# A change to a kernel

A Trainium2 kernel in raw Bass. Each change is traced through the code before it is run; then its result is given, and at the end why.

## The inputs

From the reference program:

~~~python
D_MODEL = 1024
BATCH = 1
SEQ = 512
DEPTH = 2
N_CONV_LAYERS = DEPTH // 2
N_ATTN_LAYERS = DEPTH - N_CONV_LAYERS
CONV_WIDTH = 3
HEAD_DIM = 64
N_HEADS = D_MODEL // HEAD_DIM
BRANCHES = ((128, 1), (512, 4), (2048, 16))
N_BRANCHES = len(BRANCHES)
Q_WIDTH = N_BRANCHES * N_HEADS * HEAD_DIM
D_FF = -(-8 * D_MODEL // (3 * 256)) * 256
ROPE_THETA = 10000.0
RMS_EPS = 1e-6
NEG_INF = -1e30
DEPTH_2 = 1
D_MIX = D_MODEL
N_Q_HEADS = 8
N_KV_HEADS = 2
Q_PER_KV = N_Q_HEADS // N_KV_HEADS
D_ATTN = N_Q_HEADS * HEAD_DIM
D_CONV = D_MIX - D_ATTN
CONV_WIDTH_2 = 31
WINDOW = 128
BLOCK = 128
N_BUCKETS = 32
MAX_EXACT = N_BUCKETS // 2
MAX_DISTANCE = 128
D_FF_2 = int(math.ceil(8 * D_MODEL / 3 / 256) * 256)
EPS = 1e-6
D_Q = N_Q_HEADS * HEAD_DIM
D_KV = N_KV_HEADS * HEAD_DIM
D_IN = D_Q + 2 * D_KV + 2 * D_CONV
_drawn_inputs = setup_inputs
def setup_inputs(seed=0):
    out = dict(first_inputs(seed))
    for name, value in second_inputs(seed + 1).items():
        if name != "x":
            out[name + "_2"] = value
    return out
def setup_inputs(seed=0):
    import zlib
    import numpy as np
    out = dict(_drawn_inputs(seed))
    spreads = {}
    factors = {'ffn_post_g_2': 3.055, 'conv_dw_b_2': 3.68, 'conv_ln_b_2': 7.568, 'attn_sinks_2': 8.0}
    for name, (base, spread) in spreads.items():
        noise = np.random.default_rng([zlib.crc32(name.encode()), seed]).standard_normal(out[name].shape)
        drawn = base * np.exp(spread * noise) if base else spread * noise
        out[name] = __import__('jax').numpy.asarray(drawn.astype(out[name].dtype))
    for name, factor in factors.items():
        out[name] = (out[name] * factor).astype(out[name].dtype)
    return out
~~~

## The kernel

This version passes the check below. Parts that the changes do not touch are left out, as marked.

~~~python
import itertools
import math
from contextlib import ExitStack
import numpy as np
import concourse.bass as bass
from concourse import mybir
F32 = mybir.dt.float32
F32R = mybir.dt.float32r
BF16 = mybir.dt.bfloat16
I32 = mybir.dt.int32
ACT = mybir.ActivationFunctionType
ALU = mybir.AluOpType
AX = mybir.AxisListType
P = 128
S = 512
# ... lines 16 to 18 left out
FC = D_FF // P
HD = 64
# ... lines 21 to 27 left out
PE_BLOCK = CB - 1
# ... lines 29 to 32 left out
GROUP = 9
# ... lines 34 to 36 left out
PIECES = [(0, 1), (1, 2), (2, 4), (4, 6), (6, 8)]
# ... lines 38 to 42 left out
QKV = DOWN_A + FC // 2
# ... lines 44 to 54 left out
EV_GROUP = 8
EV_CONV, EV_FFN_A = 0, 12
EV_QKV = EV_FFN_A + FC
# ... lines 58 to 67 left out
CDB = CDW + TAPS2 * CB
LNG = CDB + CB
# ... lines 70 to 72 left out
POST_GAIN = [None, G_MIX_POST, G_FFN_POST, G_MIX_POST + KC, G_FFN_POST + KC, G2_MIX_POST, G2_FFN_POST]
LAST_ROWS = [None, FFN_A - 1, QKV - 1, FFN_B - 1, IN2 - 1, FFN_C - 1, UNITS - 1]
KEPT = [(), (1, 2, 3), (1, 2, 3), (), (1, 2, 3), ()]
# ... lines 76 to 87 left out
HALVES = [slice(0, S // 2), slice(S // 2, S)]
PLAIN = 4
Q = S
QB11, QT1, QT3, QT2, QB22, QB21, QT4 = range(7)
RAW_OF = {QB11: 0, QT4: 1, QB22: 2, QB21: 3}
# ... lines 93 to 115 left out
class SelfOrder:
    def __init__(self, eng, sem):
        self.eng, self.sem, self.n, self.i, self.per = eng, sem, 0, None, 0
    def mark(self, ins):
        ins.then_inc(self.sem, 1)
        self.n += 1
# ... lines 122 to 124 left out
    def wait(self, back=0):
        self.eng.wait_ge(self.sem, self.value(back))
    def link(self, ins):
        self.mark(ins)
        self.wait()
    def enter(self, i, per):
        self.i, self.per, self.start = i, per, self.n
    def leave(self, turns):
        assert self.n - self.start == self.per, (self.n - self.start, self.per)
        self.i = None
# ... lines 135 to 143 stand in the diff
def interleaved(units, chunks):
    done = 0
    for n, (pair, names) in enumerate(GROUP_STEPS):
        for name in names:
            yield "step", pair, name
        upto = units * chunks * (n + 1) // len(GROUP_STEPS)
# ... lines 150 to 167 left out
def program(nc, x_t, pos, w_all, par, par2, masks, ident_c, zr_c, rel, onehot, skew, h_save, out_t):
    ctx = ExitStack()
    with ctx:
        cursor = [-(-nc.sbuf_base // 32) * 32]
        def sb(name, shape, dt=F32, at=None):
            size = int(np.prod(shape[1:])) * (2 if dt == BF16 else 4)
            if at is None:
                at = cursor[0]
                cursor[0] += -(-size // 32) * 32
            assert at + size <= nc.sbuf_usable_end, (name, at + size)
            return nc.alloc_sbuf_tensor_at(name, shape, dt, offset=at)
        def sem(name):
            return ctx.enter_context(nc.semaphore(name))
# ... lines 181 to 217 left out
        tail = region + 3 * K16
        u1 = sb("u1", [P, 2, S + 2], at=tail)
        cg = sb("cg", [P, 2, S], at=tail + 4160)
        cv = sb("cv", [P, 2, S], at=tail + 4160 + 4096)
        o_t = sb("o_t", [P, KC, S], at=region)
        qk = sb("qk", [P, 12, S], at=tail)
# ... lines 224 to 230 stand in the diff
        v2 = sb("v2", [P, 4, P], at=tail + 8192 + 2048)
        u2_at = tail + 8192 + 4096
        u2 = sb("u2", [P, CB, S + 32], at=u2_at)
        c2_at = u2_at + CB * (S + 32) * 4
        c2 = sb("c2", [P, CB, S], at=c2_at)
        bias2 = sb("bias2", [P, 8, 256], at=c2_at + CB * S * 4)
        par2_s = sb("par2_s", [P, P2COLS], at=c2_at + CB * S * 4 + 8192)
        sq = sb("sq", [P, KC, S], at=region + K16)
        work_at = cursor[0]
# ... lines 240 to 242 left out
        sin_t = sb("sin_t", [P, S])
        par_s = sb("par_s", [P, PCOLS])
        mask_b = sb("mask_b", [P, 3 * P], BF16)
        ident = sb("ident", [P, P])
        ident_b = sb("ident_b", [P, P], BF16)
        zr = sb("zr", [P, P + 3])
# ... lines 249 to 255 stand in the diff
        pt = sb("pt", [P, 2, 256], at=5 * S * 4 + work_at)
# ... lines 257 to 266 stand in the diff
        PADDED = TAPS2 - 1 + S
        u_hi = sb("u_hi", [P, PADDED], F32R, at=region + K16 + 4 * S * 4)
        u_lo = sb("u_lo", [P, PADDED], F32R, at=region + 2 * K16 + 4 * S * 4)
        rel_s = sb("rel_s", [P, 8], at=region)
        onehot_s = sb("onehot_s", [P, 384], at=region + 64)
        erow = sb("erow", [P, 384], at=region + 2048)
# ... lines 273 to 276 left out
        bank = [ctx.enter_context(nc.psum_tensor(f"bank{i}", [P, S], F32)) for i in range(8)]
# ... lines 278 to 281 left out
        evac = sem("evac")
# ... lines 283 to 346 left out
        at_exp = sem("at_exp")
        at_perm = sem("at_perm")
        at_diff = sem("at_diff")
        at_c0 = sem("at_c0")
        at_cm = sem("at_cm")
        at_scaled = sem("at_scaled")
# ... lines 353 to 359 stand in the diff
        b_row = sem("b_row")
        b_rowcopied = sem("b_rowcopied")
        b_scores = sem("b_scores")
        b_logits = sem("b_logits")
        b_negmax = sem("b_negmax")
# ... lines 365 to 396 left out
        dve_order = sem("dve_order")
        block = ctx.enter_context(nc.Block())
        PRE_GAIN = [G_MIX_PRE, G_FFN_PRE, None, G_FFN_PRE + KC, G2_MIX_PRE, G2_FFN_PRE]
        def parts_of(u):
            if not QKV <= u < ATT_OUT:
                return [(slice(0, UNIT), None)]
            lam = (u - QKV) % GROUP
            col = G_MIX_PRE + KC if lam < 6 and lam % 2 == 0 else G_KV
            if lam < 7:
                return [(slice(256 * k, 256 * k + 256), gain(col + k)) for k in range(KC)]
            half = KC // 2
            return [(slice(512 * k, 512 * k + 512), gain(col + half * (lam - 7) + k)) for k in range(half)]
# ... lines 409 to 423 left out
        def _(sp):
            for n in range(len(PIECES)):
# ... lines 426 to 428 left out
                if n >= 2:
                    first, last = PIECES[n]
                    sp.dma_start(h[:, first:last, :], x_t[first:last].rearrange("m p s -> p m s")).then_inc(first_x[n], 16)
            sp.dma_start(ident[:], ident_c).then_inc(tables_loaded, 16)
            sp.dma_start(zr[:], zr_c).then_inc(tables_loaded, 16)
            sp.dma_start(mask_f[:], masks).then_inc(tables_loaded, 16)
            sp.dma_start(pos_i[:], pos.to_broadcast([P, S])).then_inc(tables_loaded, 16)
# ... lines 436 to 441 left out
            for n, (hf, first, last) in enumerate(END_PARTS):
                sp.wait_ge(end_ready, n + 1)
                sp.dma_start(out_t[first:last, :, HALVES[hf]].rearrange("m p s -> p m s"),
                             h[:, first:last, HALVES[hf]]).then_inc(out_written, 16)
            sp.wait_ge(out_written, 16 * len(END_PARTS))
        @block.gpsimd
        def _(pool):
# ... lines 449 to 451 left out
            for n in range(8):
                pool.wait_ge(unit_done, CONV_IN + 4 + n)
                pool.dma_start(skew[n:n + 1], erow[n:n + 1, :].unsqueeze(1).to_broadcast([1, P, 384])).then_inc(skew_written, 16)
# ... lines 455 to 462 left out
        def _(act):
# ... lines 464 to 476 left out
            def round_parts(u, parts, last):
                for part, g in parts:
                    ins = nc.scalar.activation(w_hi[slot(u)][:, part], w_raw[u % 2][:, part], ACT.Copy,
                                               scale=1.0 if g is None else g)
# ... lines 481 to 490 left out
            def post_norm(t):
                for i, m in enumerate(Y_ORDER[t]):
# ... lines 493 to 500 left out
                    if t == 3:
                        dst = y_sq[:, i, :]
                    else:
                        dst = work[:, ACC if i == 0 else 1 + i % 2, :]
# ... lines 505 to 517 left out
            def pre_norm_hi(t, m, c=slice(0, S)):
                scale = 1.0 if PRE_GAIN[t] is None else gain(PRE_GAIN[t] + m)
# ... lines 520 to 545 left out
            def ffn(fi, t, u0, ev):
# ... lines 547 to 549 left out
                def forms():
                    act.wait_ge(unit_done, u0 + 2)
                    for n, (src, dst) in enumerate(((1, FS2), (2, FS3), (0, FS1), (3, FS4))):
                        act.wait_ge(x_formed, 4 * fi + (2, 3, 3, 4)[n])
                        nc.scalar.activation(form_hi[dst][:], x_sum[src][:], ACT.Copy,
                                             scale=-1.0 if dst == FS2 else 1.0).then_inc(form_rounded, 1)
                def round_quarter(l, q, i=None):
                    p, f = (u0 + l) % 2, l % 2
                    src = w_sum[f][:, quarter(q)] if q in (QT1, QT3, QT2) else w_raw[p][:, quarter(RAW_OF[q])]
# ... lines 559 to 606 left out
                for pair in range(2):
                    act.wait_ge(evac, ev + 2 * pair + 1)
# ... lines 609 to 638 left out
            def ff_round(fi, c):
                act.wait_ge(ff_made, 11 * fi + c + 1)
                nc.scalar.activation(ring_hi[ring_of(c)][:].rearrange("p a s -> p (a s)"), ff[:, c, :],
                                     ACT.Copy).then_inc(ffhi_done, 1)
# ... lines 643 to 655 left out
            for n, (first, last) in enumerate(PIECES[:2]):
                act.dma_start(h[:, first:last, :],
                              x_t[first:last].rearrange("m p s -> p m s")).then_inc(first_x[n], 16)
# ... lines 659 to 664 left out
            for n, (first, last) in enumerate(PIECES):
                act.wait_ge(first_landed[n], 16 if n == 0 else 32)
                for p in range(2):
# ... lines 668 to 672 left out
                    ins = nc.scalar.activation(w_hi[p][:, piece(n)], w_raw[p][:, piece(n)], ACT.Copy)
# ... lines 674 to 679 left out
                for m in range(first, last):
# ... lines 681 to 684 left out
            for l in range(12):
                if l == 5:
                    for n, dst in enumerate((sin_t, cos_t)):
                        act.wait_ge(angle_ready, n + 1)
                        nc.scalar.activation(dst[:], (work[:, 4, :], work[:, 5, :])[n], ACT.Sin).then_inc(trig_done, 1)
                    nc.scalar.preload_act_table_set("natural_log_exp_and_others")
                if l % 3 == 2:
                    for m in range(2):
                        b = 2 * (l // 3) + m
                        act.wait_ge(mixf_ready, b + 1)
                        nc.scalar.activation(mix_hi[:, b, :], cg[:, m, :], ACT.Copy).then_inc(mixhi_done, 1)
# ... lines 696 to 708 left out
            def attend(group, pair, name):
                def cnt(per, n):
                    return pair_count(group, pair, per, n)
                if name[0] == "S":
                    for it, a in itertools.product(SCORED[name], range(2)):
                        act.wait_ge(at_negmax, cnt(16, 2 * it + a + 1))
# ... lines 715 to 733 stand in the diff
                    for j in range(4):
                        at = 64 * (j % 2) + 32 * half
                        act.dma_start(qk[at:at + 32, j // 2::2, :],
                                      qk_next[32 * j:32 * j + 32, half::2, :]).then_inc(qk_moved, 16)
            for lam in range(2, GROUP - 2):
                round_unit(QKV + lam + 2)
# ... lines 740 to 751 left out
            def mix_hi_block(b):
                act.wait_ge(at_out, 2 * b + 3)
                nc.scalar.activation(mix_hi[:, b, :], o_t[:, b, :], ACT.Copy).then_inc(mixhi_done, 1)
# ... lines 755 to 759 left out
            for n, (pair, names) in enumerate(GROUP_STEPS):
                for name in names:
                    attend(3, pair, name)
# ... lines 763 to 769 left out
                if fill and fill[0] == 0 and fill[2]:
# ... lines 771 to 775 left out
                    nc.scalar.activation(part[:, m, :], bank[2 + m % 2][:], ACT.Copy).then_inc(fill_saved, 1)
# ... lines 777 to 789 left out
            for l in range(7):
                if l in (1, 3):
                    for m in range(2):
                        act.wait_ge(evac, EV_IN2 + l + 1)
# ... lines 794 to 796 left out
                if l == 4:
                    act.wait_ge(gated, 1)
                    nc.scalar.activation(u_hi[:], u2[:, PE_BLOCK, 0:PADDED],
                                         ACT.Copy).then_inc(uhi_done, 1)
                    nc.scalar.preload_act_table_set("natural_log_exp_and_others")
            def exponentials(t):
# ... lines 803 to 805 left out
                for hh in range(8):
                    nc.scalar.activation(x[:, hh, lo:256], x[:, hh, lo:256], ACT.Exp, scale=-1.0,
                                         bias=nm2s[t % 2][:, hh:hh + 1],
                                         accum_out=l2s[t % 2][:, hh:hh + 1]).then_inc(b_exp, 1)
                nc.scalar.activation(es2s[t % 2], es2s[t % 2], ACT.Exp).then_inc(b_exp, 1)
            def tile_hi(t):
                act.wait_ge(b_av, t + 1)
                nc.scalar.activation(mix_hi[:, 0:4, t * P:(t + 1) * P],
                                     bank[6][:].rearrange("p (b c) -> p b c", b=4),
                                     ACT.Copy).then_inc(mixhi_done, 1)
            act.wait_ge(v_turned, 1)
            nc.scalar.activation(v2[:].rearrange("p t c -> p (t c)"), bank[4][:], ACT.Copy).then_inc(v2_ready, 1)
            exponentials(0)
            for t in range(4):
# ... lines 820 to 822 left out
                for hh in range(DVE_HEADS[t], 8):
                    act.wait_ge(b_exp, 9 * t + hh + 1)
                    nc.scalar.activation(x[:, hh, lo:256], x[:, hh, lo:256], ACT.Copy,
                                         scale=rl2[:, hh:hh + 1]).then_inc(b_prob, 1)
                if t:
                    act.wait_ge(b_av, t)
                for n in range(4):
# ... lines 830 to 834 left out
                    elif n == 2 and t == 3:
                        act.wait_ge(unit_done, DIAG2 + 2)
                        nc.scalar.activation(c2[:, PE_BLOCK, :], bank[7][:], ACT.Identity,
                                             bias=par2_s[:, CDB + PE_BLOCK:CDB + PE_BLOCK + 1]).then_inc(pe_conv_taken, 1)
                    if n % 2 == 0:
                        act.wait_ge(b_trans, 2 * t + n // 2 + 1)
                    dst = pt2[:, n, :].rearrange("p (h k) -> p h k", h=2)[:, :, lo:256]
                    nc.scalar.activation(dst, bank[4 + n % 2][:].rearrange("p (h k) -> p h k", h=2)[:, :, lo:256],
                                         ACT.Copy).then_inc(b_ptcopy, 1)
# ... lines 844 to 861 left out
            for b in range(CB):
                act.wait_ge(ln_scaled, b + 1)
                nc.scalar.activation(c2[:, b, :], c2[:, b, :], ACT.Silu, bias=par2_s[:, LNB + b:LNB + b + 1],
                                     scale=par2_s[:, LNG + b:LNG + b + 1]).then_inc(z_done, 1)
# ... lines 866 to 882 left out
            def end_square(hf, m):
                act.wait_ge(end_done, 7 * hf + m + 1)
                if m == 0:
                    dst, src = work[:, ACC, :], bank[0][:]
                else:
# ... lines 888 to 892 left out
                    dst, src = work[:, row, HALVES[half]], bank[m][:, HALVES[hf]]
                nc.scalar.activation(dst, src, ACT.Square).then_inc(end_sq, 1)
            def end_copy(hf, m):
                c = slice(0, S) if m == 0 else HALVES[hf]
                nc.scalar.activation(y[:, m, c], bank[m][:, c], ACT.Copy,
                                     scale=gain(POST_GAIN[6] + m)).then_inc(end_copied, 1)
# ... lines 899 to 914 left out
        def _(dve):
# ... lines 916 to 969 left out
            def post_norm(t):
# ... lines 971 to 975 left out
                def weights_rest(i):
                    if t < 5 and i in pieces:
# ... lines 978 to 980 left out
                        first, last = pieces[i]
# ... lines 982 to 1016 left out
            def residual(t, m, c=slice(0, S)):
                src = bank[m][:, c] if m in KEPT[t] else y[:, m, c]
# ... lines 1019 to 1045 left out
            def ffn(fi, t, u0, ev):
# ... lines 1047 to 1098 left out
                def split_quarters(l, step, i=None):
# ... lines 1100 to 1109 left out
                    src = (raw[:, quarter(0)], w_sum[f][:, cols], raw[:, 2 * Q:4 * Q], raw[:, quarter(RAW_OF[QT4])])[step]
                    v.tensor_tensor(f_lo[f][:, cols], src, f_hi[f][:, cols].bitcast(F32),
                                    ALU.subtract).then_inc(w_split if step == 3 else q_split, 1)
                def out_crossed(l, i=None):
                    n, at = l - PLAIN, 4 * (l % 2)
                    first, mixed, side, crossed = kept[l % 2]
# ... lines 1116 to 1223 left out
            v.tensor_scalar(erow[0:8, :], bank[2][0:8, 0:384], HD ** 0.5, None, ALU.mult).then_inc(b_rowcopied, 1)
# ... lines 1225 to 1227 left out
            v.tensor_copy(ident_b[:], ident[:]).then_inc(casts_ready, 1)
            def rotary_angles():
                order.link(v.tensor_copy(work[:, 3, :], pos_i[:]))
                order.link(v.tensor_scalar(ang[:], work[:, 3, :], gain(INV_FREQ), None, ALU.mult))
                for n in range(2):
                    r = work[:, 4 + n, :]
                    order.link(v.tensor_scalar(turn[:], ang[:], 1.0 / (2 * math.pi), 0.25 * n, ALU.mult, ALU.add))
                    src = ang[:]
                    for part in (TWO_PI_1, TWO_PI_2, TWO_PI_3):
                        order.link(v.scalar_tensor_tensor(r, turn[:], -part, src, ALU.mult, ALU.add))
                        src = r
# ... lines 1239 to 1242 left out
            for l in range(12):
# ... lines 1244 to 1248 left out
                if l % 3 == 0:
                    if l == 0:
                        order.link(v.tensor_tensor(work[:, 2, :], r_pre[:], r_pre[:], ALU.mult))
                    for m in range(2):
                        ins = scaled(work[:, m, :], b[m][:], work[:, 2, :])
                        if m:
                            ins.then_inc(evac, 1)
                        else:
                            order.mark(ins)
                elif l % 3 == 1:
                    dve.wait_ge(evac, l)
                    for m in range(2):
                        ins = scaled(u1[:, m, 2:S + 2], b[m][:], work[:, m, :])
                        if m:
                            ins.then_inc(evac, 1)
                        else:
                            order.mark(ins)
                    dve.wait_ge(evac, l + 1)
                    order.wait()
                    for tap in range(TAPS1):
                        for m in range(2):
                            w = gain(CONVW + tap * KC + 2 * g3 + m)
                            src = u1[:, m, tap:tap + S]
# ... lines 1272 to 1277 left out
                else:
                    if g3:
                        dve.wait_ge(mixhi_done, 2 * g3)
                    for m in range(2):
                        ins = scaled(cg[:, m, :], b[m][:])
                        if m:
                            ins.then_inc(evac, 1)
                        else:
                            order.mark(ins)
                    order.wait()
                    dve.wait_ge(evac, l + 1)
                    for m in range(2):
                        v.tensor_tensor(cg[:, m, :], cg[:, m, :], cv[:, m, :], ALU.mult).then_inc(mixf_ready, 1)
# ... lines 1291 to 1306 left out
            v.tensor_tensor(cos_t[:], cos_t[:], r_pre[:], ALU.mult)
            order.mark(v.tensor_tensor(sin_t[:], sin_t[:], r_pre[:], ALU.mult))
            order.wait()
            v.memset(cm, 0.0).then_inc(at_out, 1)
            def rotate_first(lam, b, group):
                f = 1.0 if lam % 2 else HD ** -0.5
                if group or lam:
                    dve.wait_ge(rope_done, 6 * group + lam)
                v.scalar_tensor_tensor(turned[:, 0, :], b[0][:], f, cos_t[:], ALU.mult, ALU.mult)
                return v.scalar_tensor_tensor(turned[:, 3, :], b[0][:], f, sin_t[:], ALU.mult, ALU.mult)
            def rotate_second(lam, b, group):
                br, is_k = lam // 2, lam % 2
                f = 1.0 if is_k else HD ** -0.5
                dst = [qk_next[:, 4 * br + 2 * is_k + n, :] for n in range(2)]
                if br:
                    dst = [d.rearrange("p (r n) -> p n r", r=4) for d in dst]
                def seen(slot):
                    t_ = turned[:, slot, :]
                    return t_.rearrange("p (n r) -> p n r", r=4) if br else t_
                v.scalar_tensor_tensor(turned[:, 1, :], b[1][:], f, sin_t[:], ALU.mult, ALU.mult)
                v.scalar_tensor_tensor(turned[:, 2, :], b[1][:], f, cos_t[:], ALU.mult, ALU.mult).then_inc(evac, 1)
                dve.wait_ge(evac, EV_QKV + EV_GROUP * group + lam + 1)
# ... lines 1329 to 1337 stand in the diff
                    ins = take_v(0, t, V0_BANKS[t // 2][:, (t % 2) * 256:(t % 2) * 256 + 256])
                ins.then_inc(evac, 1)
            def take_v12(t):
                for br in (1, 2):
                    ins = take_v(br, t, V12_BANKS[t][:, (br - 1) * 256:br * 256])
                ins.then_inc(evac if t == 3 else v12_taken, 1)
            def take_v12_banks(group):
                for t in range(3):
                    dve.wait_ge(v12_bank, 3 * group + t + 1)
                    take_v12(t)
            def attend(group, pair, name):
                def cnt(per, n):
                    return pair_count(group, pair, per, n)
                if name[0] == "S":
                    if name == "S0":
                        dve.wait_ge(at_out, cnt(2, 1))
                    for it, a in itertools.product(SCORED[name], range(2)):
# ... lines 1355 to 1357 left out
                        dve.wait_ge(at_scores, cnt(8, 2 * (it // 2) + a + 1))
                        if it >= 6:
                            dve.wait_ge(at_trans, cnt(16, 2 * (it - 6) + a + 1))
                        v.tensor_tensor_reduce(p_slot(it, a)[:, lo:256], scores_of(it, a, lo),
                                               mask_b[:, m0:m0 + 256 - lo], -1.0,
                                               -NEG if it < 4 else nm0r[:, n:n + 1], ALU.add, ALU.min,
                                               (nm0 if it < 4 else nm)[:, n:n + 1]).then_inc(at_negmax, 1)
                    if pair == 0 and name == "S1":
                        take_v12(3)
                    if name == "S7":
# ... lines 1368 to 1374 stand in the diff
                    k = ITEM_ORDER[it]
                    lo = P if it == 0 else 0
                    for a in range(2):
                        dve.wait_ge(at_trans, cnt(16, 2 * k + a + 1))
                        if k:
                            dve.wait_ge(at_av, cnt(16, 2 * (k - 1) + a + 1))
                        if it < 4:
                            c = (256 - lo) // P
                            src = bank[4 + a][:, lo:256].rearrange("p (c i r) -> p c r i", c=c, r=4)
                            dst = pt[:, a, lo:256].rearrange("p (c r i) -> p c r i", c=c, r=4)
                            if c == 1:
                                v.tensor_copy(dst[:, 0], src[:, 0]).then_inc(at_ptcopy, 1)
                            else:
                                v.tensor_copy(dst, src).then_inc(at_ptcopy, 1)
                        else:
                            v.tensor_copy(pt[:, a, :], bank[4 + a][:, 0:256]).then_inc(at_ptcopy, 1)
                elif name == "FACTOR":
                    dve.wait_ge(at_c0, cnt(1, 1))
                    for j in range(4):
                        rows = slice(32 * j, 32 * j + 32)
                        dst = cm[rows, :].rearrange("p (r j a) -> p r j a", r=4, j=4)[:, :, j, :]
# ... lines 1396 to 1402 stand in the diff
                        for a in range(2):
# ... lines 1404 to 1418 stand in the diff
                if lam < 6:
                    rotate_first(lam, banks_of(lam), 0)
                    rotate_second(lam, banks_of(lam), 0)
                elif lam == 6:
                    v.tensor_copy(r_col[:], bank[2][:, 0:8]).then_inc(rcol_ready, 1)
# ... lines 1424 to 1432 stand in the diff
                    rest_unit(QKV + GROUP)
            for g in range(1, 4):
                u0 = QKV + GROUP * g
                if g > 1:
                    rest_unit(u0)
# ... lines 1438 to 1444 left out
                for kind, x, step in interleaved(6, 16):
                    if kind == "step":
                        attend(g - 1, x, step)
                        if (x, step) == (1, "S0"):
# ... lines 1449 to 1461 left out
            def mix_lo_block(b):
                dve.wait_ge(mixhi_done, KC + b + 1)
                v.tensor_tensor(mix_lo[:, b, :], o_t[:, b, :], mix_hi[:, b, :].bitcast(F32),
# ... lines 1465 to 1470 left out
            for n, (pair, names) in enumerate(GROUP_STEPS):
                if n == 31:
                    dve.wait_ge(at_av, 16 * KC)
                    dve.wait_ge(w_rounded, FFN_B + 2)
                    rest_parts(FFN_B + 1, quarters(FFN_B + 1)[0:2], False)
                for name in names:
                    attend(3, pair, name)
# ... lines 1478 to 1497 left out
                if FILL_B <= n < FILL_B + KC and n != 25:
                    for m in (5, 6) if n == 26 else (n - FILL_B,):
# ... lines 1500 to 1504 left out
                        v.tensor_tensor(part[:, m, :], part[:, m, :], bank[2 + m % 2][:],
                                        ALU.add).then_inc(fill_added, 1)
# ... lines 1507 to 1519 left out
            first = [(tap, 0) for tap in range(10, TAPS2)]
# ... lines 1521 to 1529 left out
            def conv_taps(n):
                for tap, b in [taps.pop(0) for _ in range(min(n, len(taps)))]:
                    w = par2_s[:, CDW + tap * CB + b:CDW + tap * CB + b + 1]
                    src = u2[:, b, tap:tap + S]
# ... lines 1534 to 1539 left out
            def conv_signal():
                order.wait()
                v.tensor_copy(st[:, 64:65], st[:, 0:1]).then_inc(conv_ready, 1)
# ... lines 1543 to 1671 left out
            def end_scale(hf, q):
                rows, c = end_rows(hf, q)
# ... lines 1674 to 1695 left out
        def _(pe):
            mm = nc.tensor.matmul
# ... lines 1698 to 1854 left out
            def rows(u, c, hi, lo, start=False, i=None, per=2, taken={}, banks=range(KC), base=None):
# ... lines 1856 to 1987 left out
            def attend(group, pair, name):
                def cnt(per, n):
                    return pair_count(group, pair, per, n)
                if name[0] == "S":
                    first = int(name[1])
                    if first % 2:
                        return
                    for a in range(2):
                        if first:
                            pe.wait_ge(at_negmax, cnt(16, 2 * (first - 1) + a + 1))
                    parts = []
                    for it in (first, first + 1):
                        t = it % 4
                        keys = slice((t - 1) * P if t else 0, (t + 1) * P)
                        if it < 4:
                            parts.append((t, 0, keys, P if it == 0 else 0))
                        else:
                            parts += [(t, br, slice(t * P, (t + 1) * P), (br - 1) * P) for br in (1, 2)]
                    for n, (t, br, keys, lo) in enumerate(parts):
                        for a in range(2):
                            rows_ = slice(HD * a, HD * a + HD)
                            at = 256 * (t % 2) + lo
                            ins = mm(bank[a][:, at:at + keys.stop - keys.start], qk[rows_, 4 * br + pair, t * P:(t + 1) * P],
                                     qk[rows_, 4 * br + 2 + pair, keys], start=True, stop=True)
                            if n == len(parts) - 1:
                                ins.then_inc(at_scores, 1)
                elif name[0] == "T":
                    it = int(name[1])
                    k = ITEM_ORDER[it]
                    for a in range(2):
                        if it < 4:
                            pe.wait_ge(at_scaled, cnt(8, 2 * it + a + 1))
                        else:
                            pe.wait_ge(at_exp, cnt(16, 2 * it + a + 1))
                        src = p_slot(it, a)
                        if k:
                            pe.wait_ge(at_ptcopy, cnt(16, 2 * (k - 1) + a + 1))
                        elif pair == 0:
                            pe.wait_ge(v12_taken, 3 * group + 2)
                        for c in range(1 if it == 0 else 0, 2):
                            ins = nc.tensor.transpose(bank[4 + a][:, c * P:(c + 1) * P],
                                                      src[:, c * P:(c + 1) * P], ident[:])
                        ins.then_inc(at_trans, 1)
                elif name[0] == "V":
                    it = int(name[1])
                    k = ITEM_ORDER[it]
                    t = it % 4
                    if k == 0:
# ... lines 2036 to 2056 stand in the diff
                    pe.wait_ge(at_negmax, cnt(16, 8))
                    for r in range(4):
                        for j in range(4):
# ... lines 2060 to 2065 stand in the diff
                        ins = mm(bank[5][:, 0:8], zr[:, 3 - r:3 - r + P], cm[:, 8 * r:8 * r + 8],
                                 start=r == 0, stop=r == 3)
                    ins.then_inc(at_perm, 1)
            for lam in range(2, 6):
                if lam == 3:
                    pe.wait_ge(xr_ready, 3)
                unit(QKV + lam, lam, EV_QKV)
            pe.wait_ge(evac, EV_QKV + 4)
            for n in range(8):
                cols = slice(n, S, 4) if n < 4 else slice((n - 4) * P, (n - 3) * P)
                ins = mm(bank[2][:, n:n + 1], r_pre[0:1, cols], ones[0:1, 0:1], start=True, stop=True)
            ins.then_inc(rcol_ps, 1)
            v0_unit(QKV + 6)
            pe.wait_ge(evac, EV_QKV + 6)
            v12_unit(QKV + 7, 0)
            v12_unit(QKV + 8, 1)
            for g in range(1, 4):
                u0 = QKV + GROUP * g
                pe.wait_ge(evac, EV_QKV + EV_GROUP * g - 1)
                pe.wait_ge(qk_moved, MOVE * g)
                for kind, x, step in interleaved(6, 16):
                    if kind == "step":
                        attend(g - 1, x, step)
                    elif kind == "chunk":
# ... lines 2090 to 2093 left out
                        elif step == KC and x:
                            pe.wait_ge(evac, EV_QKV + EV_GROUP * g + x)
# ... lines 2096 to 2102 left out
                pe.wait_ge(at_ptcopy, 32 * g)
                pe.wait_ge(at_out, 1 + 4 * g)
                v12_unit(u0 + 7, 0)
                v12_unit(u0 + 8, 1)
            def fill_bank(stage, m, half):
                if stage == 0:
# ... lines 2109 to 2114 left out
                    first = half
                else:
# ... lines 2117 to 2122 left out
                    first = 2
# ... lines 2124 to 2128 left out
            pe.wait_ge(evac, EV_QKV + 4 * EV_GROUP - 1)
# ... lines 2130 to 2148 left out
            for m in range(2, KC):
                if m == 2:
                    pe.wait_ge(fill_added, KC)
                elif m == 4:
                    pe.wait_ge(at_ptcopy, 16 * KC)
                elif m == 6:
                    pe.wait_ge(at_out, 2 * KC + 1)
# ... lines 2156 to 2165 left out
            pe.wait_ge(evac, EV_IN2 + 6)
# ... lines 2167 to 2176 left out
            def scores2(t):
# ... lines 2178 to 2180 left out
                for b in range(4):
                    for kv in range(2):
                        rows_ = slice(HD * kv, HD * kv + HD)
# ... lines 2184 to 2326 left out
        for br in range(3):
# ... lines 2328 to 2355 left out
def constants():
# ... lines 2357 to 2362 left out
    ident = np.eye(P, dtype=np.float32)
# ... lines 2364 to 2373 left out
    return masks, ident, zr, onehot, np.tile(inv_freq, 4)[:, None]
def kernel(**inputs):
# ... lines 2376 to 2378 left out
    masks, ident, zr, onehot, inv_freq = constants()
# ... lines 2380 to 2408 left out
~~~

## The check

Each version is built for the chip and then run in the instruction-level simulator with its race detector on. The run must end, and the outputs must be finite and agree with the reference within bounds. A version can fail by a data race, a semaphore race, a deadlock, NaN or inf, wrong values, a read of memory that it has not written, or a refusal by the build. The simulator fills memory that was never written with NaN and refuses most reads of bytes that still belong to an earlier tile.

## Change 1, to the kernel above

~~~diff
--- before.py
+++ after.py
@@ -135,9 +135,9 @@
         self.n = self.start + self.per * turns
 def run(i, per, v):
     return v if i is None else per * i + v
-PAIR_STEPS = (["S0"], ["S1"], ["S2"], ["S3"], ["MAXPERM", "S4"], ["T4", "S5"], ["V4", "T5", "S6"],
-              ["V5", "T6", "S7"], ["V6", "T7", "FACTOR"], ["V7", "FACTORPERM"], ["T0"], ["V0", "T1"],
-              ["V1", "T2"], ["V2", "T3"], ["V3"], ["OUT"])
+PAIR_STEPS = (["S0"], ["S1"], ["S2"], ["S3"], ["MAXPERM", "S4"], ["LPERM", "T4", "S5"], ["V4", "T5", "S6"],
+              ["V5", "T6", "S7"], ["V6", "T7", "FACTOR"], ["V7", "FACTORPERM"], ["T0", "LSUM"], ["V0", "T1", "LWIDE"],
+              ["V1", "T2"], ["V2", "T3", "LTURN"], ["V3", "LROW"], ["OUT"])
 SCORED = {"S0": (0, 1), "S1": (), "S2": (2, 3), "S3": (), "S4": (4, 5), "S5": (), "S6": (6,), "S7": (7,)}
 ITEM_ORDER = {4: 0, 5: 1, 6: 2, 7: 3, 0: 4, 1: 5, 2: 6, 3: 7}
 GROUP_STEPS = [(pair, names) for pair in range(2) for names in PAIR_STEPS]
@@ -224,7 +224,9 @@
         qk_next = sb("qk_next", [P, 12, S], at=region + K16)
         turned = sb("turned", [P, 4, S], at=region + K16 + 12 * S * 4)
         v_at = tail + 12 * S * 4
-        v1s = [sb(f"v1s{b}", [P, 4, 2, 3 * HD], at=v_at + b * 4 * 2 * 3 * HD * 4) for b in range(3)]
+        v1s = [sb(f"v1s{b}", [P, 4, 2, P], at=v_at + b * 4 * 2 * P * 4) for b in range(3)]
+        l_wide = sb("l_wide", [P, 8, HD], at=v_at + 3 * 4 * 2 * P * 4)
+        l_row = sb("l_row", [P, S], at=v_at + 3 * 4 * 2 * P * 4 + S * 4)
         p2s = [sb(f"p2s{n}", [P, 8, 256], at=region + 8192 * n) for n in range(2)]
         q2 = sb("q2", [P, 4, S], at=tail)
         k2 = sb("k2", [P, S], at=tail + 8192)
@@ -249,7 +251,7 @@
         ones = sb("ones", [P, P])
         eps_t = sb("eps_t", [P, 1])
         r_col = sb("r_col", [P, 8])
-        st = sb("st", [P, 96])
+        st = sb("st", [P, 112])
         ACC, TMP, RQ = 0, 3, 5
         p0 = sb("p0", [P, 2, 4, 256], at=work_at)
         pq = sb("pq", [P, 2, 256], at=4 * S * 4 + work_at)
@@ -257,10 +259,10 @@
         r_pre_p = r_pre[:].rearrange("p (a k) -> p a k", a=2)
         def p_slot(it, a):
             return p0[:, a, it, :] if it < 4 else pq[:, a, :] if it % 2 == 0 else r_pre_p[:, a, :]
-        ln_l = sb("ln_l", [P, 2, S], at=work_at)
         pt2 = sb("pt2", [P, 4, S], at=work_at)
         nm0, nm0r, nm, c0, c0n, cm, cdiff = (st[:, 0:8], st[:, 8:16], st[:, 16:24], st[:, 24:32],
                                       st[:, 32:40], st[:, 40:72], st[:, 72:80])
+        l0, l_dil, l_all, l_inv = st[:, 80:88], st[:, 88:96], st[:, 96:104], st[:, 104:112]
         nm2s, l2s, es2s = [[st[:, at + 8 * n:at + 8 * n + 8] for n in range(2)] for at in (0, 16, 32)]
         nsink, rl2 = st[:, 48:56], st[:, 56:64]
         ln_squares = p2s[0]
@@ -353,7 +355,10 @@
         at_trans = sem("at_trans")
         at_ptcopy = sem("at_ptcopy")
         at_av = sem("at_av")
-        at_rl = sem("at_rl")
+        at_lsum = sem("at_lsum")
+        at_lwide = sem("at_lwide")
+        at_lturn = sem("at_lturn")
+        at_lrow = sem("at_lrow")
         at_out = sem("at_out")
         v12_bank = sem("v12_bank")
         v12_taken = sem("v12_taken")
@@ -715,19 +720,17 @@
                         part = p_slot(it, a)[:, P if it == 0 else 0:256]
                         n = 2 * (it % 4) + a
                         nc.scalar.activation(part, part, ACT.Exp, scale=-1.0,
-                                             bias=(nm0 if it < 4 else nm)[:, n:n + 1]).then_inc(at_exp, 1)
+                                             bias=(nm0 if it < 4 else nm)[:, n:n + 1],
+                                             accum_out=(l0 if it < 4 else l_dil)[:, n:n + 1]).then_inc(at_exp, 1)
                 elif name == "FACTOR":
                     act.wait_ge(at_diff, cnt(1, 1))
                     nc.scalar.activation(c0, cdiff, ACT.Exp).then_inc(at_c0, 1)
-                elif name == "V3":
-                    for a in range(2):
-                        act.wait_ge(at_av, cnt(16, 15 + a))
-                        l_rows = slice(HD, P) if a == 0 else slice(0, HD)
-                        o_rows = slice(0, HD) if a == 0 else slice(HD, P)
-                        nc.scalar.activation(ln_l[o_rows, a, :], bank[6 + a][l_rows, :], ACT.Ln).then_inc(at_rl, 1)
-                        act.wait_ge(at_rl, cnt(4, 2 * a + 1))
-                        nc.scalar.activation(ln_l[o_rows, a, :], ln_l[o_rows, a, :], ACT.Exp,
-                                             scale=-1.0).then_inc(at_rl, 1)
+                elif name == "LWIDE":
+                    act.wait_ge(at_lsum, cnt(1, 1))
+                    nc.scalar.activation(l_wide[:], l_inv.unsqueeze(2).to_broadcast([P, 8, HD]), ACT.Copy).then_inc(at_lwide, 1)
+                elif name == "LROW":
+                    act.wait_ge(at_lturn, cnt(1, 1))
+                    nc.scalar.activation(l_row[:], bank[7][:], ACT.Copy).then_inc(at_lrow, 1)
             def move_qk(group):
                 act.wait_ge(rope_done, 6 * group + 6)
                 for half in range(2):
@@ -1329,9 +1332,9 @@
                 v.tensor_tensor(dst[0], seen(0), seen(1), ALU.subtract)
                 v.tensor_tensor(dst[1], seen(2), seen(3), ALU.add).then_inc(rope_done, 1)
             def take_v(br, t, src):
-                src = src.rearrange("p (a c d) -> p a c d", a=2, c=2)
+                src = src.rearrange("p (a d) -> p a d", a=2)
                 col = r_col[:, (4 if br == 0 else 0) + t:(4 if br == 0 else 0) + t + 1]
-                dst = v1s[br][:, t, :, :].rearrange("p a (c d) -> p a c d", c=3)[:, :, 0:3:2, :]
+                dst = v1s[br][:, t, :, :]
                 return v.tensor_scalar(dst, src, col, None, ALU.mult)
             def take_v0():
                 for t in range(4):
@@ -1368,7 +1371,7 @@
                         dve.wait_ge(at_negmax, cnt(16, 16))
                         v.tensor_tensor(cdiff, nm, nm0r, ALU.subtract).then_inc(at_diff, 1)
                 elif name == "MAXPERM":
-                    dve.wait_ge(at_perm, cnt(2, 1))
+                    dve.wait_ge(at_perm, cnt(3, 1))
                     order.link(v.tensor_copy(nm0r, bank[4][:, 0:8]))
                 elif name[0] == "T":
                     it = int(name[1])
@@ -1396,7 +1399,7 @@
                         ins = v.tensor_copy(dst, c0[rows, :].rearrange("p (r a) -> p r a", r=4))
                     ins.then_inc(at_cm, 1)
                 elif name == "FACTORPERM":
-                    dve.wait_ge(at_perm, cnt(2, 2))
+                    dve.wait_ge(at_perm, cnt(3, 3))
                     order.link(v.tensor_copy(c0n, bank[5][:, 0:8]))
                     for t in range(4):
                         lo = P if t == 0 else 0
@@ -1404,15 +1407,18 @@
                             dve.wait_ge(at_exp, cnt(16, 2 * t + a + 1))
                             v.tensor_scalar(p0[:, a, t, lo:256], p0[:, a, t, lo:256],
                                             c0n[:, 2 * t + a:2 * t + a + 1], None, ALU.mult).then_inc(at_scaled, 1)
+                elif name == "LSUM":
+                    dve.wait_ge(at_perm, cnt(3, 2))
+                    order.link(v.tensor_tensor(l_all, bank[7][:, 0:8], c0, ALU.mult))
+                    dve.wait_ge(at_exp, cnt(16, 16))
+                    order.link(v.tensor_tensor(l_all, l_all, l_dil, ALU.add))
+                    v.reciprocal(l_inv, l_all).then_inc(at_lsum, 1)
                 elif name == "OUT":
-                    for a in range(2):
-                        dve.wait_ge(at_rl, cnt(4, 2 * a + 2))
-                        rows = slice(0, HD) if a == 0 else slice(HD, P)
-                        blk = 2 * group + pair
-                        dst = o_t[rows, blk, :].rearrange("p (n r) -> p r n", r=4)
-                        v.tensor_tensor(dst, bank[6 + a][rows, :].rearrange("p (r n) -> p r n", r=4),
-                                        ln_l[rows, a, :].rearrange("p (r n) -> p r n", r=4),
-                                        ALU.mult).then_inc(at_out, 1)
+                    dve.wait_ge(at_lrow, cnt(1, 1))
+                    dve.wait_ge(at_av, cnt(16, 16))
+                    dst = o_t[:, 2 * group + pair, :].rearrange("p (n r) -> p r n", r=4)
+                    v.tensor_tensor(dst, bank[6][:].rearrange("p (r n) -> p r n", r=4),
+                                    l_row[:].rearrange("p (r n) -> p r n", r=4), ALU.mult).then_inc(at_out, 2)
             for lam in range(GROUP):
                 if lam < 7:
                     dve.wait_ge(unit_done, QKV + lam + 1)
@@ -1424,9 +1430,6 @@
                     dve.wait_ge(rcol_ready, 1)
                     order.wait()
                     take_v0()
-                if lam == 3:
-                    for b in range(3):
-                        order.mark(v.memset(v1s[b][:, :, :, HD:2 * HD], 1.0))
                 if 2 <= lam <= GROUP - 3:
                     rest_unit(QKV + lam + 2)
                 if lam == 7:
@@ -2036,21 +2039,25 @@
                         pe.wait_ge(at_out, cnt(2, 1))
                         if pair == 0:
                             pe.wait_ge(evac, EV_QKV + EV_GROUP * (group + 1))
-                    for a in range(2):
-                        pe.wait_ge(at_ptcopy, cnt(16, 2 * k + a + 1))
-                        for c in range(1 if it == 0 else 0, 2):
-                            br = 0 if it < 4 else 1 + c
-                            tile = t - 1 + c if it < 4 else t
-                            vv = v1s[br][:, tile, pair, a * HD:a * HD + P]
+                    first = 1 if it == 0 else 0
+                    for c in range(first, 2):
+                        br = 0 if it < 4 else 1 + c
+                        tile = t - 1 + c if it < 4 else t
+                        for a in range(2):
+                            if c == first:
+                                pe.wait_ge(at_ptcopy, cnt(16, 2 * k + a + 1))
+                            rows_ = slice(HD * a, HD * a + HD)
+                            vv = v1s[br][:, tile, pair, rows_]
                             rhs = pt[:, a, c * P:(c + 1) * P]
                             if it < 4:
-                                out = bank[6 + a][:].rearrange("p (r n) -> p r n", r=4)[:, :, 32 * t:32 * t + 32]
+                                out = bank[6][rows_, :].rearrange("p (r n) -> p r n", r=4)[:, :, 32 * t:32 * t + 32]
                                 rhs = rhs.rearrange("p (r i) -> p r i", r=4)
                             else:
-                                out = bank[6 + a][:, t * P:(t + 1) * P]
+                                out = bank[6][rows_, t * P:(t + 1) * P]
                             ins = mm(out, vv, rhs, start=k == 0 and c == 0, stop=k == 7 and c == 1,
                                      skip_group_check=True)
-                        ins.then_inc(at_av, 1)
+                            if c == 1:
+                                ins.then_inc(at_av, 1)
                 elif name == "MAXPERM":
                     if pair == 0:
                         pe.wait_ge(v12_taken, 3 * group + 1)
@@ -2060,6 +2067,21 @@
                             ins = mm(bank[4][32 * j:32 * j + 32, 2 * r:2 * r + 2], ident[:, r::4],
                                      nm0[:, 2 * j:2 * j + 2], start=True, stop=True)
                     ins.then_inc(at_perm, 1)
+                elif name == "LPERM":
+                    pe.wait_ge(at_exp, cnt(16, 8))
+                    if pair == 0:
+                        pe.wait_ge(evac, EV_QKV + EV_GROUP * (group + 1))
+                    for r in range(4):
+                        for j in range(4):
+                            ins = mm(bank[7][32 * j:32 * j + 32, 2 * r:2 * r + 2], ident[:, r::4],
+                                     l0[:, 2 * j:2 * j + 2], start=True, stop=True)
+                    ins.then_inc(at_perm, 1)
+                elif name == "LTURN":
+                    pe.wait_ge(at_lwide, cnt(1, 1))
+                    for t in range(4):
+                        ins = nc.tensor.transpose(bank[7][:, t * P:(t + 1) * P],
+                                                  l_wide[:, 2 * t:2 * t + 2, :].rearrange("p a d -> p (a d)"), ident[:])
+                    ins.then_inc(at_lturn, 1)
                 elif name == "FACTORPERM":
                     pe.wait_ge(at_cm, cnt(1, 1))
                     for r in range(4):
~~~

### Trace

1. The hunks, in order.
 - PAIR_STEPS gains LPERM (step 5), LSUM (10), LWIDE (11), LTURN (13), LROW (14).
 - `v1s` shrinks from `[P,4,2,192]` to `[P,4,2,128]`; `l_wide` and `l_row` are placed behind it.
 - `st` grows from 96 to 112 columns; `ln_l` goes; `l0, l_dil, l_all, l_inv` take columns 80 to 111.
 - `at_rl` is replaced by `at_lsum, at_lwide, at_lturn, at_lrow`.
 - ACT: the exponentials gain `accum_out`; the Ln/Exp block at V3 goes; LWIDE and LROW come.
 - DVE: `take_v` writes densely; `at_perm` waits use 3 per pair; LSUM is new; OUT is one instruction with `then_inc(at_out, 2)`; the ones memset goes.
 - PE: V writes both heads into bank 6; LPERM and LTURN write bank 7.

2. Space. Each `v1s` is 4·2·128·4 = 4096 bytes, so the three end at v_at+12288. `l_wide` is 8·64·4 = 2048 bytes, to 14336; `l_row` is 2048, to 16384. The old `v1s` ended at 18432, so the new set lies inside the old span. `st` adds 64 bytes; the total cannot be formed.

3. Does a later buffer land on the new names too early? v_at = tail+24576, so `l_wide` is tail+36864..38912 and `l_row` tail+38912..40960. With D_CONV = 512 there are four blocks: `c2_at` = tail+12288+8704 = tail+20992, `bias2` = tail+29184..37376, and `par2_s` starts at tail+37376. These overlap `l_wide`, where the old `v1s[2]` lay, read by V matmuls up to V3. LTURN stands before V3 on PE, and the Trainium skill states that matmuls complete in program order, so an `at_av` or `at_out` wait covers `l_wide` as well. Of these, `l_row` is reached only if `par2_s` has 384 columns or more. Its loading lines and P2COLS are left out; no printed line shows a clobber.

4. Values of V. `take_v` splits 256 columns as (a=2, d=128) into `v1s[br][:, t, :, :]`; head a of a pair lies at 64a..64a+63, as `vv = v1s[br][:, tile, pair, rows_]` reads it. The ones have no reader left. The removed marks leave `order.n` lower in the Python count, and later waits use that same count.

5. Do two heads in one bank destroy each other's accumulation? Item 4 is k=0: c=0, a=0 starts on partitions 0–63; c=0, a=1 starts on 64–127; then c=1 adds on each. The Trainium skill's PSUM page says a starting matmul clears bits over the bank times the quadrants written, here 0–1 and then 2–3. The clears are disjoint. Items 5, 6, 7 write columns 128.., 256.., 384.. with clear bits, so c=0 overwrites and c=1 adds. Item 0 has first=1, so only c=1, accumulating on columns `32t` of each r. Item 3 ends with stop. All sums are complete.

6. Counts of V. Each item still gives two `at_av` increments, a=0 then a=1, both at c=1; item 0's first trip is also c=1. The `at_ptcopy` wait comes at c==first for each a, before any read of `pt[:, a]`. Sixteen per pair matches OUT's `cnt(16, 16)`.

7. `at_perm`: PE issues MAXPERM (step 4), LPERM (5), FACTORPERM (9). DVE waits `cnt(3,1)`, `cnt(3,3)`, `cnt(3,2)` respectively for MAXPERM, FACTORPERM, LSUM. For the second pair these are 4, 6, 5. PE is the sole incrementer.

8. Is the sum the right one? For items 4–7 the row is position 4p+t, columns 2t+a. `l0` has natural rows. LPERM gives bank 7 row 32j+i, column 2r+a = `l0[4i+r, 2j+a]`, natural position 128j+4i+r = 4(32j+i)+r. That is the dilated order of `l_dil` and `c0`. `l0` is taken before `p0` is scaled, and LSUM multiplies it by `c0`, the same factor. `l_dil` sums branches 1 and 2 over 256 columns. Item 0 sums only its 128 valid columns.

9. Is the reciprocal laid out right? `l_wide[p, 2t+a, d]` turned gives row 64a+d, column 128t+p of bank 7; bank 6 holds head a at rows 64a+d, columns r·128+n. They agree, and the OUT rearrangement is the old one over all 128 rows. The transpose operand is contiguous [128,128] F32; OUT has just one PSUM input.

10. Is bank 7 free at LPERM? Pair 0 waits `evac ≥ EV_QKV + 8(group+1)`, the eighth increment of that group, made by `take_v12(3)` in DVE's S1; the old V4 used that same point to claim banks 6 and 7. For pair 1 the prior reader is LROW on ACT: LROW raises `at_lrow`, OUT waits on it and raises `at_out`, DVE's S0 waits `cnt(2,1)`, then `at_negmax`, then `at_exp`, and LPERM waits `at_exp` 8 more. Ordered. Inside a pair, LTURN overwrites bank 7 only after `at_lwide`, which follows `at_lsum`, which follows the DVE read.

11. Do the small statistics race between pairs? `l0`, `l_dil`, `l_inv`, `l_row` and `l_wide` all have their last reader before OUT in the chain perm, lsum, lwide, lturn, lrow, out; their next writers come after S0's `at_out` wait. Within LSUM both dependent steps use `order.link`, and `c0` was already awaited by DVE at FACTOR. Other uses of `st[:, 80:96]` during attention are not printed.

12. Deadlock? LPERM needs eight exponentials, fed by S0 and S2 scores issued at steps 0 and 2. LTURN (13) needs LWIDE (11), which needs LSUM (10), which needs LPERM and 16 exponentials from S7 at step 7. DVE's T0 before LSUM needs V7 (step 9) and T0 on PE, both earlier than LTURN. LROW (14) needs LTURN; OUT (15) needs LROW and V3. Every edge goes back in step order. The interleaved ACT work is partly left out.

13. `at_out` goes 1, 3, 5, .. 17. Waits printed are 1+2·pair count, `1 + 4 * g`, `2 * b + 3`, `2 * KC + 1`, all odd values reached. The Trainium skill's constraint that compute semaphores increment "by 1" makes an increment of 2 a question for the builder. Since the same field carries 16 for DMAs, no printed line decides a refusal.

14. After group 3, banks 6 and 7 are taken at m == 6 behind `at_out ≥ 17`, which now implies LROW too. Between groups `at_out ≥ 1 + 4g` does the same for `v12_unit`.

15. Weighing: no fault follows from the printed lines. The riskiest new access is LPERM's write into bank 7, closed by the `evac` wait for pair 0 and the `at_out` chain for pair 1. The residue is the single increment of 2 and hidden reuse of `l_row` or `st` columns. The forecast is a pass.

Verdict before the run: it passes the check (chance of passing: 77 in 100).

### Result

The version passed the check. It also gave the right result on a Trainium2 chip.

## Why change 1 passed

A near version failed with a data race:

~~~text
PsumBankConflict: PSUM bank conflict (core 0): PE WRITE(bank4) and the earlier DVE READ(bank4) both use PSUM bank 4, partitions 0-31, and nothing orders them: the earlier instruction is DVE instruction #642 and engine PE is only synchronized with DVE instructions through #633.
Prior Instruction I-3698 : DVE TensorCopy wait:S[at_perm]>=1 out=[dt.float32@st_141_set+8:[[112, 128], [1, 8]]] in=[dt.float32@bank4_set:[[512, 128], [1, 8]]]  update:S[dve_order]++1
[cut]
~~~

From that version to this one:

~~~diff
--- before.py
+++ after.py
@@ -1410,5 +1410,5 @@
                 elif name == "LSUM":
                     dve.wait_ge(at_perm, cnt(3, 2))
-                    order.link(v.tensor_tensor(l_all, bank[4][:, 256:264], c0, ALU.mult))
+                    order.link(v.tensor_tensor(l_all, bank[7][:, 0:8], c0, ALU.mult))
                     dve.wait_ge(at_exp, cnt(16, 16))
                     order.link(v.tensor_tensor(l_all, l_all, l_dil, ALU.add))
@@ -2070,7 +2070,9 @@
                 elif name == "LPERM":
                     pe.wait_ge(at_exp, cnt(16, 8))
+                    if pair == 0:
+                        pe.wait_ge(evac, EV_QKV + EV_GROUP * (group + 1))
                     for r in range(4):
                         for j in range(4):
-                            ins = mm(bank[4][32 * j:32 * j + 32, 256 + 2 * r:258 + 2 * r], ident[:, r::4],
+                            ins = mm(bank[7][32 * j:32 * j + 32, 2 * r:2 * r + 2], ident[:, r::4],
                                      l0[:, 2 * j:2 * j + 2], start=True, stop=True)
                     ins.then_inc(at_perm, 1)
~~~

The easiest place to break is LPERM's target bank, since its wait is weak: `pe.wait_ge(at_exp, cnt(16, 8))` covers only items 0 to 3, whose exponentials do not depend on the MAXPERM copy. The near version wrote the sums to `bank[4]`, columns 256 on, while DVE's `v.tensor_copy(nm0r, bank[4][:, 0:8])` could still be reading columns 0 to 7. The message names that read (TensorCopy waiting `at_perm` >= 1) and a PE write to partitions 0-31; the PE instruction is cut, so it is likely LPERM's first matmul. Disjoint columns do not help: the PSUM skill page has the collision per bank and quadrant, and the message agrees.

Here LPERM writes `bank[7]`. For pair 0, `pe.wait_ge(evac, EV_QKV + EV_GROUP * (group + 1))` follows `take_v12(3)`. For pair 1 the earlier LROW read is ordered through `at_lrow`, OUT's `at_out`, DVE's S0 wait, `at_negmax` and `at_exp`. T4 may still write `bank[4]`: its `at_exp` wait, `cnt(16, 2 * it + a + 1)`, needs item 4, whose `at_negmax` DVE issues after the linked copy.

The trace in hindsight. The forecast was right. Step 10 decided it, by ordering LPERM's bank 7 write for both pairs. Step 3 is false where it says `l_row` is reached "only if `par2_s` has 384 columns or more": from tail+37376, 384 columns end at tail+38912, exactly where `l_row` starts, so more than 384 are needed for `par2_s` to reach it. Step 3 is also false that the old `v1s[2]` was read up to V3: items 0 to 3 take `br = 0`, so V7 was its last reader in a pair, and only a wait that also covers LTURN protects `l_wide`. Step 11 is false that every last reader comes before OUT, since OUT itself reads `l_row`; the order still holds, because the next pair's S0 waits for OUT's `at_out`. The trace never asked why bank 4 would have been unsafe. Steps 3, 11 and 12 leaned on left-out lines. The pass settles step 13: the builder accepts the increment of 2, and the chip gave the right result with it, although the Trainium skill states 1 for compute semaphores. It also shows no clobber of `l_row` or the `st` columns in that run.

To carry over. When an added matmul borrows columns of a PSUM bank, check that the waits PE has passed by then imply the last other-engine access to that bank in the same partitions has finished, even where the columns are disjoint.
